# A change to a kernel

A Trainium2 kernel in raw Bass. Each change is traced through the code before it is run; then its result is given, and at the end why.

## The inputs

From the reference program:

~~~python
D_MODEL = 1024
BATCH = 1
SEQ = 512
DEPTH = 2
HEAD_DIM = 64
NSA_Q_HEADS = 6
NSA_KV_HEADS = 2
NSA_HPG = NSA_Q_HEADS // NSA_KV_HEADS
NSA_WIDTH = NSA_Q_HEADS * HEAD_DIM
N_BRANCH = 3
NSA_KV_COLS = N_BRANCH * 2 * NSA_KV_HEADS * HEAD_DIM
CMP_BLOCK = 32
CMP_STRIDE = 16
CMP_HIDDEN = 64
SEL_BLOCK = 64
SEL_TOP_N = 16
WINDOW = 512
FORCE_SCORE = 1.0e4
GLA_HEADS = 6
GLA_DK = 32
GLA_DV = 64
GLA_WIDTH = GLA_HEADS * GLA_DV
GLA_GATE_RANK = 16
GLA_GATE_NORM = 16.0
GLA_CHUNK = 64
POOL_WINDOWS = (2, 4, 8, 16)
POOL_GROUPS = 4
POOL_GROUP = 64
POOL_WIDTH = POOL_GROUPS * POOL_GROUP
MIX_WIDTH = NSA_WIDTH + GLA_WIDTH + POOL_WIDTH
SPLIT_SIZES = (NSA_WIDTH, NSA_KV_COLS, NSA_Q_HEADS * N_BRANCH,
               GLA_HEADS * GLA_DK, GLA_HEADS * GLA_DK, GLA_WIDTH, GLA_GATE_RANK, GLA_WIDTH,
               POOL_WIDTH)
P_IN = sum(SPLIT_SIZES)
D_FF = 4 * D_MODEL
ROPE_THETA = 500000.0
ROPE_DIM = HEAD_DIM // 4
Q_BLOCK = 128
SEL_Q_BLOCK = 32
LN_EPS = 1e-5
NA_QC = 16
def setup_inputs(seed=0):
    out = dict(first_inputs(seed))
    for name, value in second_inputs(seed + 1).items():
        if name != "x":
            out[name + "_2"] = value
    return out
def setup_inputs(seed=0):
    import zlib
    import numpy as np
    out = dict(_drawn_inputs(seed))
    spreads = {}
    factors = {'cmp_pos': 8.815,
     'gla_w_gate2': 2.931,
     'gla_b_gate': 8.0,
     'gla_norm_g': 22.282,
     'pool_scale': 25.904,
     'b_sink_2': 8.0}
    for name, (base, spread) in spreads.items():
        noise = np.random.default_rng([zlib.crc32(name.encode()), seed]).standard_normal(out[name].shape)
        drawn = base * np.exp(spread * noise) if base else spread * noise
        out[name] = __import__('jax').numpy.asarray(drawn.astype(out[name].dtype))
    for name, factor in factors.items():
        out[name] = (out[name] * factor).astype(out[name].dtype)
    return out
~~~

## The kernel

This version passes the check below. Parts that the changes do not touch are left out, as marked.

~~~python
from contextlib import ExitStack, contextmanager
import numpy as np
import concourse.bass as bass
from concourse import mybir
F32 = mybir.dt.float32
F32R = mybir.dt.float32r
ALU = mybir.AluOpType
ACT = mybir.ActivationFunctionType
AX = mybir.AxisListType
P = 128
S = 512
D = 1024
DC = D // P
QT = S // P
UNIT = 1024
DEPTH = 2
ALPHA = (2 * DEPTH) ** 0.25
# ... lines 18 to 24 left out
N_PROJ = 21
# ... lines 26 to 28 left out
V_LN = 0
V_RMS = 64
# ... lines 31 to 58 left out
    122: [("read_out", 1)], 123: [("read", 2)], 125: [("silu", 2)], 127: [("read_copy", 2)], 129: [("read_sq", 2)],
    132: [("read_norm", 2)], 135: [("read_out", 2)], 138: [("pools", 0)], 144: [("scores", 0)],
    147: [("values_in", 0)], 149: [("exps", (0, i)) for i in range(5)], 150: [("scores", 1)], 153: [("norm", 0)],
    155: [("values_in", 1)]}
# ... lines 63 to 70 stand in the diff
    return (0, 1, 4, 5, 7)[i] if i < 5 else (i + 1) % 2
def banks_embed(i):
    return (5, 0, 1, 4, 6, 5, 0, 1)[i]
EMB_BANKS = ((6, 7, 5, 0), (1, 4, 6, 7))
def together(width, lag=None):
# ... lines 76 to 78 left out
            order += [(t, k) for t in range(width)]
        if lag is not None and k >= lag:
            order.append((width, k - lag))
# ... lines 82 to 91 stand in the diff
    at, due = 0, []
    n = yield
    while True:
        out_ = []
        for _ in range(n):
            if at < n_tiles * 8 + 8 * part:
# ... lines 98 to 101 left out
                if at <= n_tiles * 8:
                    m, kc = order[at - 1] if at <= len(order) else divmod(at - 1, 8)
                    if kc == 7:
                        out_.append(("unit", m))
                        if turned(m):
                            due.append((m, at + (12 if at <= len(order) else 3)))
                else:
                    b = at - n_tiles * 8
                    if b % 8 == 0:
                        out_.append(("unit", n_tiles + b // 8 - 1))
# ... lines 112 to 117 left out
    at = moved = 0
# ... lines 119 to 125 left out
        for _ in range(n):
# ... lines 127 to 222 left out
class Count:
    def __init__(self, eng):
        self.eng, self.n, self.loops, self.homes = eng, {}, [], []
    def start(self, route):
        self.route, self.i = route, 0
        self.homes = []
    def peek(self):
        return self.route(self.i)
    def at(self, name, back=0, div=1, mult=1):
        v = (self.n.get(name, 0) // div - back) * mult
        for i, per in self.loops:
            k = per.get(name, 0) // div * mult
            if k:
                v = i * k + v
        return v
    def tick(self, name, k=1):
        self.n[name] = self.n.get(name, 0) + k
    def next_tile(self):
        self.b = b = self.peek()
        self.i += 1
        self.tick("tile")
        self.tick(f"used{b}")
        self.homes.append((b, self.n[f"used{b}"]))
        return b
    def skip_tiles(self, n):
        for _ in range(n):
            self.next_tile()
    def wait(self, sem, k=1):
        self.tick(sem.name, k)
        self.eng.wait_ge(sem, self.at(sem.name))
    @contextmanager
    def loop(self, rounds, **per):
        if rounds == 1:
            yield 0
            return
        start = dict(self.n)
        with self.eng.Fori(0, rounds) as i:
            self.loops.append((i, per))
            yield i
            self.loops.pop()
        did = {k: v - start.get(k, 0) for k, v in self.n.items() if v != start.get(k, 0)}
        assert did == per, f"one round adds {did}"
        for k, v in per.items():
            self.n[k] += v * (rounds - 1)
def build(nc, stream, x_t, p_t, small, vecs, tab1, tab_a, tab_b, consts, out):
    n_units = stream.shape[0]
    with ExitStack() as ctx:
        place = [16512]
        def at(name, shape, dt=F32, offset=None):
            size = int(np.prod(shape[1:])) * 4
            if offset is None:
                offset = place[0]
                place[0] += (size + 31) // 32 * 32
            return nc.alloc_sbuf_tensor_at(name, shape, dt, offset=offset)
        def sem(name):
            s = ctx.enter_context(nc.semaphore(name))
            return s
# ... lines 280 to 289 left out
        sq = [at(f"sq{i}", [P, S]) for i in range(2)]
        tmp = [at(f"tmp{i}", [P, S]) for i in range(2)]
        prod = [at(f"prod{i}", [P, S]) for i in range(2)]
        acc = at("acc", [P, S])
        rs = at("rs", [P, S])
        rs_in = at("rs_in", [P, S])
        ident = at("ident", [P, P])
        ones = at("ones", [P, P])
        vec = at("vec", [P, V_N])
        mix_at = place[0]
        mid = at("mid", [P, FF2C, 2, S], F32R)
# ... lines 301 to 361 left out
        bank = [ctx.enter_context(nc.psum_tensor(f"bank{i}", [P, S], F32)) for i in range(8)]
        raw_in = [sem(f"raw_in{i}") for i in range(4)]
        apart_in = sem("apart_in")
        hi_done = sem("hi_done")
        split_done = sem("split_done")
        unit_done = sem("unit_done")
        bank_free = [sem(f"bank_free{i}") for i in range(8)]
        relu_done = sem("relu_done")
        mid_hi, mid_ready = sem("mid_hi"), sem("mid_ready")
        sq_done, acc_done = sem("sq_done"), sem("acc_done")
# ... lines 372 to 377 stand in the diff
        part_made, h_ready = sem("part_made"), sem("h_ready")
        consts_in = sem("consts_in")
        h_in = [sem(f"h_in{i}") for i in range(4)]
# ... lines 381 to 440 left out
        def _(sp):
            c = Count(sp)
            for n in range(n_units):
# ... lines 444 to 448 left out
                if n >= 4:
                    held = max(u for u in range(n) if u not in APART and in_ring(u) == in_ring(n) - 4)
                    sp.wait_ge(unit_done, held + 1)
# ... lines 452 to 457 left out
        def _(pool):
            c = Count(pool)
            pool.dma_start(ident[:, :], consts[0]).then_inc(consts_in, 16)
            pool.dma_start(ones[:, :], consts[1]).then_inc(consts_in, 16)
# ... lines 462 to 465 left out
            def acc_read():
                k = c.n.get("stats", 0)
                if k:
                    pool.wait_ge(stat_done, k)
                c.tick("stats")
            def square_sums():
                acc_read()
                c.wait(pre_done)
                pool.memset(acc[:, :], 0.0).then_inc(acc_done, 1)
                c.wait(acc_done)
                for m in range(DC - 1):
                    c.wait(sq_done)
                    pool.tensor_tensor(acc[:, :], acc[:, :], sq[m % 2][:, :], ALU.add).then_inc(acc_done, 1)
                    c.wait(acc_done)
                c.tick("sq_done")
            def z_sums():
                acc_read()
                for m in range(DC - 1):
                    b = c.next_tile()
                    if m == 0:
                        pool.wait_ge(bank_free[b], c.at(f"used{b}"))
                    if m:
                        pool.wait_ge(bank_free[b], c.at(f"used{b}"))
                        pool.tensor_tensor(acc[:, :], h[:, 0, :] if m == 1 else acc[:, :], h[:, m, :],
# ... lines 490 to 495 stand in the diff
            def window_sums(k):
                a, b = acc[:, :], rs_in[:, :]
                src = proj[:, PU + k, :]
                cur, nxt, w, res = src, a, 1, {}
                for _ in range(2 + 2 * k):
                    pool.tensor_copy(nxt[:, 0:w], cur[:, 0:w])
                    link(pool.tensor_tensor(nxt[:, w:S], cur[:, w:S], cur[:, 0:S - w], ALU.add))
# ... lines 503 to 505 left out
                for e in range(2):
                    r = slice(e * HD, e * HD + HD)
                    ins = pool.tensor_tensor(win[r, :], res[(2, 4, 8, 16)[2 * k + e]][r, :],
                                             tb1[r, T_ICNT + k * S:T_ICNT + k * S + S], ALU.mult)
                link(ins)
                pool.tensor_tensor(src, win[:, :], src, ALU.subtract).then_inc(pooled, 1)
                c.wait(pooled)
            def first_mixers(order):
                c.start(banks_first)
                for stage, k in plan_n(order):
                    if stage == "unit" and k < N_PROJ:
                        b = c.next_tile()
                        if k in ROPED:
                            pool.wait_ge(bank_free[b], c.at(f"used{b}"))
# ... lines 520 to 523 left out
                            pool.tensor_tensor(ap, ap, rt, ALU.add).then_inc(rope_done, 1)
                        elif PU <= ORDER[k] < PU + 2:
                            pool.wait_ge(bank_free[b], c.at(f"used{b}"))
                            window_sums(ORDER[k] - PU)
                    elif stage == "part":
                        c.next_tile()
            def after(units_):
                pool.wait_ge(unit_done, units_)
            ffn, ple = 2 * FF2C + 3 * DC, 2 + DC
            u = 0
            for layer in range(DEPTH):
                if layer:
                    after(u)
                else:
                    pool.wait_ge(raw_in[1], 16)
                pool.dma_start(sm[:, SM_G2:], small[layer, :, SM_G2:]).then_inc(g2_in, 16)
                pool.dma_start(sm[:, 0:SM_G2], small[layer, :, 0:SM_G2]).then_inc(sm_in, 16)
                pool.dma_start(tb1[:, :], tab1).then_inc(tab_in, 16)
# ... lines 542 to 550 stand in the diff
                pool.wait_ge(bank_free[c.b], c.at(f"used{c.b}"))
                link(pool.tensor_tensor(rt, rt, sin, ALU.mult))
                pool.tensor_tensor(ap, ap, rt, ALU.add).then_inc(rotated, 1)
                c.tick("rope")
            def ropes_a():
                c.start(banks_mixer)
                for stage, k in plan_a():
                    if stage == "unit" and k < A_NEED:
                        c.next_tile()
                        if k % A_TILES < A_QK:
                            rope(aq[k // A_TILES % 2][:, k % A_TILES, :], tba[:, A_SIN:A_SIN + S])
                    elif stage == "part":
                        c.next_tile()
            def ropes_b():
                c.start(banks_mixer)
                for stage, k in plan_b():
                    if stage == "unit" and k < len(B_TILES):
                        c.next_tile()
# ... lines 569 to 572 left out
            for layer in range(DEPTH):
# ... lines 574 to 589 left out
                pool.wait_ge(sq_used, DC * (2 * DEPTH + 4 * layer + 3))
# ... lines 591 to 600 left out
        def _(pe):
# ... lines 602 to 607 left out
            def free_tile():
                b = c.next_tile()
                if c.n[f"used{b}"] > 1:
                    pe.wait_ge(bank_free[b], c.at(f"used{b}", back=1))
                return bank[b][:, :]
            def unit(dst, src, chunks, start, stop, ready=None):
                pe.wait_ge(split_done, c.at("unit") + 1)
                for j, kc in enumerate(chunks):
                    if ready is not None:
                        c.wait(ready)
                    mm = piece(dst, c.n.get("unit", 0), kc % 8 * P, src, kc, start and j == 0,
                               stop and j == len(chunks) - 1)
                mm.then_inc(unit_done, 1)
                c.tick("unit")
# ... lines 622 to 625 left out
            def tiles_of(n, src, spread=(range(8),), ready=None):
                for k in range(4):
                    tile(src, spread, *((ready,) if k == 0 else ()))
                with c.loop(n // 4 - 1, unit=4 * len(spread), **TILES4):
                    for k in range(4):
                        tile(src, spread)
            def first_tiles(order, summed=True, before=None):
                u, dst = c.n["unit"], {}
                for t, kc in order:
                    if t == 0:
                        if kc == 7 and summed:
                            pre_sum()
                        c.wait(x_ready)
                    if kc == 0:
                        if before is not None:
                            before(t)
                        dst[t] = free_tile()
                        pe.wait_ge(split_done, u + t + 1)
                    mm = piece(dst[t], u + t, kc * P, x, kc, kc == 0, kc == 7)
                    if kc == 7:
                        mm.then_inc(unit_done, 1)
                        c.tick("unit")
            def read_all():
                pe.wait_ge(bank_free[c.b], c.at(f"used{c.b}"))
                if c.n.get("pairs", 0):
                    pe.wait_ge(ot_ready, c.n["pairs"])
            def stat(added, n, last, made=None):
                c.wait(added, n)
                pe.matmul(bank[2][:, :], ones[:, :], acc[:, :], start=True, stop=False)
                if made is None:
                    read_all()
                else:
                    c.wait(made, DC)
                pe.matmul(bank[2][:, :], ones[:, :], last, start=False, stop=True).then_inc(stat_done, 1)
            def stat_z():
                stat(z_added, DC - 2, h[:, DC - 1, :])
            def stat_sq():
                stat(acc_done, DC, sq[1][:, :], sq_done)
            def stat_chunks():
                for k in range(DC):
                    c.wait(sq_made)
# ... lines 667 to 672 stand in the diff
                pe.matmul(bank[3][:, :], ones[:, :], acc[:, :], start=True, stop=True).then_inc(pre_done, 1)
            def turn(groups, banks=(4, 5)):
                for g in groups:
# ... lines 676 to 678 left out
                    for i, (dst, src) in enumerate(g):
# ... lines 680 to 682 left out
            def ds():
                for n in range(8):
                    t, half = n // 2, n % 2
                    r = slice(half * 64, half * 64 + 64)
                    for hh in range(6):
                        gi, q = hh // 4, hh % 4
                        mm = pe.matmul(bank[(2, 3, 6, 7)[half * 2 + gi]][q * 32:q * 32 + 32, n // 2 * HD:n // 2 * HD + HD],
# ... lines 690 to 713 left out
            def evicted(k):
                b, used = c.homes[k]
                if c.n[f"used{b}"] == used:
                    pe.wait_ge(bank_free[b], used)
# ... lines 718 to 813 left out
            def dense_n(layer, n, order):
# ... lines 815 to 832 left out
                if m < N_PROJ and j == 7 or m >= N_PROJ and n % 8 == 7:
                    mm.then_inc(unit_done, 1)
# ... lines 835 to 839 left out
            def rest_n(layer):
                for m in range(DC):
                    dst = free_tile()
                    for j in range(DC - N_PART):
                        kc, at_ = MIXED[N_PART + j], m * (DC - N_PART) + j
                        if at_ % 8 == 0:
                            pe.wait_ge(split_done, c.at("unit") + 1)
# ... lines 847 to 849 left out
                        if at_ % 8 == 7:
                            mm.then_inc(unit_done, 1)
# ... lines 852 to 855 left out
            for layer in range(DEPTH):
# ... lines 857 to 859 left out
                for stage, k in plan_n(order):
# ... lines 861 to 885 left out
                    elif stage == "read_norm":
# ... lines 887 to 889 left out
                        pe.matmul(bank[6][:, :], tb1[:, T_B64:T_B64 + P], sq[0][:, :], start=True, stop=True).then_inc(go_stat, 1)
# ... lines 891 to 902 left out
                    elif stage == "values":
                        values(layer, k)
                c.tick("pairs", 3)
# ... lines 906 to 925 stand in the diff
                for k in range(4):
                    tile(x)
                with c.loop(FF2C // 2 - 2, unit=4, **TILES4):
                    for k in range(4):
                        tile(x)
                tiles_of(8, mid, (range(0, 8), range(8, 16), range(16, FF2C)), ready=mid_ready)
            def dense(n, n_tiles, part, o, outs0):
                m, kc = BY_THREE[n] if n < len(BY_THREE) else divmod(n, 8)
# ... lines 934 to 939 left out
                if kc == 0:
                    free_tile()
# ... lines 942 to 950 left out
                if own and kc == 7 or not own and n % 8 == 7:
                    mm.then_inc(unit_done, 1)
# ... lines 953 to 955 left out
            def rest(part, n_chunks, o, outs0):
                for m in range(DC):
                    dst = free_tile()
                    for kc in range(part, n_chunks):
                        at_ = m * (n_chunks - part) + kc - part
                        if at_ % 8 == 0:
                            pe.wait_ge(split_done, c.at("unit") + 1)
# ... lines 963 to 965 left out
                    if at_ % 8 == 7:
                        mm.then_inc(unit_done, 1)
# ... lines 968 to 1078 left out
            for layer in range(DEPTH):
# ... lines 1080 to 1088 left out
                for n in range(2):
                    pe.wait_ge(split_done, c.n["unit"] + 1)
                    for j, b in enumerate(EMB_BANKS[n]):
                        pe.wait_ge(bank_free[b], c.n[f"used{b}"])
# ... lines 1093 to 1098 left out
                        else:
                            mm.then_inc(unit_done, 1)
# ... lines 1101 to 1104 left out
                first_tiles(GATED, before=lambda t: pe.wait_ge(emb_read, 8 * layer + 3 + t))
# ... lines 1106 to 1110 left out
        def _(act):
            c = Count(act)
            def split(k=1):
                for _ in range(k):
                    n = c.n.get("split", 0)
                    if n < n_units:
                        if n in APART:
                            c.wait(apart_in, 16)
                        else:
                            act.wait_ge(raw_in[in_ring(n) % 4], c.at("ring", back=-1, div=4, mult=16))
                            c.tick("ring")
                        act.activation(wh[n % 4][:, :], raw_of(n)[:, :], ACT.Copy).then_inc(hi_done, 1)
                        c.tick("split")
            def split_after(d, counts):
                split(counts[d] if d < len(counts) else 1)
# ... lines 1126 to 1128 left out
            def rstd(src, e, dst=rs):
                link(act.activation(dst[:, :], src, ACT.Ln, bias=eps[:, e:e + 1]))
                act.activation(dst[:, :], dst[:, :], ACT.Exp, scale=-0.5).then_inc(rstd_ready, 1)
            def square(k):
                n = c.n.get("sqm", 0)
                if n >= 2:
# ... lines 1135 to 1147 stand in the diff
                    if to_x:
                        act.activation(x[:, k, 0, :], prod[k % 2][:, :], ACT.Identity, bias=bias)
                        c.tick("affine")
# ... lines 1151 to 1156 stand in the diff
                square(k)
                if k == 1:
                    split()
            def unit_over():
                if c.n.get("begun", 0):
                    c.n["begun"] -= 1
# ... lines 1163 to 1171 stand in the diff
            def rms_pre(g, then=None):
                for k in range(DC):
                    pre_chunk(g, k, h_ready)
# ... lines 1175 to 1177 left out
            def rms_post():
                c.wait(stat_done)
                rstd(bank[2][:, :], 1)
            def tile_square(n):
                for k in range(n):
                    c.wait(unit_done)
                    if k < n - 1:
                        split()
                square_of(bank[c.next_tile()][:, :])
                split()
            def square_of(src):
                k = c.n.get("sqs", 0)
                act.wait_ge(acc_done, c.at("acc") + 1)
                act.activation(sq[k % 2][:, :], src, ACT.Square).then_inc(sq_done, 1)
# ... lines 1192 to 1207 left out
            for layer in range(DEPTH):
# ... lines 1209 to 1249 left out
                for stage, k in plan_n(BY_TWO if layer else []):
                    if stage == "unit":
                        c.wait(unit_done)
# ... lines 1253 to 1274 left out
                    elif stage == "read_sq":
                        c.wait(go_copied)
                        act.activation(sq[0][:, :], tmp[0][:, :], ACT.Square).then_inc(go_sq, 1)
# ... lines 1278 to 1301 left out
                        act.wait_ge(o_done, 12 * layer + 4 * k + 4)
                        act.activation(x[:, k, 0, :], bank[7][:, :], ACT.Copy).then_inc(ot_hi, 1)
                for k in range(DC - N_PART):
# ... lines 1305 to 1330 stand in the diff
                def two(i, counts=()):
                    for k in range(2):
                        unit_over()
                        b = c.next_tile()
                        split_after(2 * k, counts)
                        act.wait_ge(bank_free[b], c.at(f"used{b}"))
                        act.activation(tmp[k][:, :], tmp[k][:, :], ACT.Silu).then_inc(gate_made, 1)
                        c.wait(unit_done)
                        c.next_tile()
                        split_after(2 * k + 1, counts)
                        c.wait(pair_made)
                        act.activation(mid[:, i * 2 + k, 0, :], prod[k][:, :], ACT.Copy).then_inc(mid_hi, 1)
                c.start(banks_gated)
                two(0, AFTER_NORM)
                two(1)
                with c.loop(FF2C // 2 - 2, split=4, ring=4, unit_done=4, pair_made=2, **TILES4) as i:
# ... lines 1347 to 1356 left out
            def rest(n_units):
                for m in range(DC):
                    b = c.next_tile()
                    ended = (m + 1) * n_units % 8 == 0
                    if ended:
                        c.wait(unit_done)
                    act.wait_ge(bank_free[b], c.at(f"used{b}"))
# ... lines 1364 to 1436 left out
            for layer in range(DEPTH):
# ... lines 1438 to 1450 left out
                def emb_out(n, j):
                    if j < 3:
                        act.wait_ge(emb_made, 6 * layer + 3 * n + j + 1)
                    else:
                        c.wait(unit_done)
# ... lines 1456 to 1466 left out
                for k in range(DC):
# ... lines 1468 to 1470 left out
                    act.wait_ge(bank_free[b], c.at(f"used{b}"))
                    act.activation(tmp[k % 2][:, :], tmp[k % 2][:, :], ACT.Sigmoid).then_inc(gate_made, 1)
# ... lines 1473 to 1477 left out
                if layer < DEPTH - 1:
                    rms_pre(g + 64)
        @block.vector
        def _(dve):
            c = Count(dve)
            def split(k=1):
                for _ in range(k):
                    n = c.n.get("hi_done", 0)
                    if n < n_units:
                        c.wait(hi_done)
                        dve.tensor_tensor(low_of(n)[:, :], raw_of(n)[:, :], wh[n % 4][:, :].bitcast(F32),
                                          ALU.subtract).then_inc(split_done, 1)
            def split_after(d, counts):
                split(counts[d] if d < len(counts) else 1)
            def link(ins):
                ins.then_inc(dve_step, 1)
                c.wait(dve_step)
            def free(ins):
                ins.then_inc(bank_free[c.next_tile()], 1)
# ... lines 1497 to 1511 stand in the diff
                                             ALU.mult, ALU.mult).then_inc(normed, 1)
                scaled(0)
                scaled(1)
                for k in range(DC):
                    if k + 2 < DC:
# ... lines 1517 to 1526 stand in the diff
                                         x[:, k, 0, :].bitcast(F32), ALU.mult, ALU.subtract).then_inc(x_ready, 1)
                if k:
                    both = 2 if k == 1 else 1
                    c.wait(sq_made, both)
                    dve.tensor_tensor(acc[:, :], sq[0][:, :] if k == 1 else acc[:, :], sq[k % 2][:, :],
                                      ALU.add).then_inc(sq_used, both)
                    c.wait(sq_used, both)
                if k == 1:
                    split()
            def residual(g, pre=None, then=None):
                c.wait(rstd_ready)
                def part(k):
                    dve.scalar_tensor_tensor(prod[k % 2][:, :], y[:, k, :], vec[:, g + k:g + k + 1], rs[:, :],
                                             ALU.mult, ALU.mult).then_inc(part_made, 1)
                def add(k):
                    c.wait(part_made)
                    dve.tensor_tensor(h[:, k, :], h[:, k, :], prod[k % 2][:, :], ALU.add).then_inc(h_ready, 1)
                part(0)
                add(0)
# ... lines 1546 to 1557 left out
            def unit_over():
                if c.n.get("begun", 0):
                    c.n["begun"] -= 1
                else:
                    c.wait(unit_done)
            def begin():
                c.wait(unit_done)
                split()
                c.tick("begun")
                c.wait(rstd_ready)
# ... lines 1568 to 1570 left out
            def copy_tile_sq(dst, n):
                for k in range(n):
                    c.wait(unit_done)
# ... lines 1574 to 1583 left out
            def gate_sum(layer, i):
# ... lines 1585 to 1591 left out
                dve.tensor_tensor_scan(gt[0][0:w, i, :], tb1[0:w, T_RESET:T_RESET + S], tmp[i][0:w, :], 0.0,
                                       ALU.mult, ALU.add).then_inc(gk_done, 1)
            def settled():
                dve.wait_ge(bank_free[c.b], c.at(f"used{c.b}"))
            def decay(i):
# ... lines 1597 to 1605 left out
                dve.tensor_tensor(b3, last, b3, ALU.subtract).then_inc(gk_done, 1)
            def end(i):
                w, kc = ((128, GK), (64, GKX))[i]
                c.wait(gla_exp)
                ins = dve.tensor_tensor(proj[0:w, kc, :], proj[0:w, kc, :], gt[0][0:w, i, :], ALU.mult)
# ... lines 1611 to 1614 left out
            def states():
                link(dve.memset(st_gla[:, 0, :, :], 0.0))
                c.wait(ds_done)
                for n in range(7):
                    for gi, w in enumerate((128, 64)):
                        ins = dve.scalar_tensor_tensor(
# ... lines 1621 to 1625 left out
            def inside(t):
                c.wait(am_done)
                for hh in range(6):
                    ins = dve.scalar_tensor_tensor(
# ... lines 1630 to 1674 left out
            def read_copy():
                c.wait(go_done)
                dve.tensor_copy(tmp[0][0:64, :], bank[2][0:64, :])
                dve.tensor_copy(tmp[0][64:128, :], bank[3][64:128, :]).then_inc(go_copied, 1)
            def read_out(layer, cc):
# ... lines 1680 to 1684 left out
                dve.tensor_tensor(proj[:, GO + cc, :], tmp[1][:, :], prod[0][:, :], ALU.mult).then_inc(go_out, 1)
                c.wait(go_out)
            def scores(layer, s):
# ... lines 1688 to 1693 left out
                for b in range(2):
                    for g in range(2):
                        dve.tensor_tensor_reduce(
                            out=sc1[s % 2][:, g, b, 0:n], in0=bank[2 + 2 * b + g][:, 0:n], in1=caus, scale=1.0,
                            scalar=-3.0e38, op0=ALU.add, op1=ALU.max, accum_out=mx1[:, s % 3, g, b:b + 1]).then_inc(score_read, 1)
                        c.wait(score_read)
                dve.tensor_scalar(nm1[:, s % 3, :, :], mx1[:, s % 3, :, :], -0.125, None, ALU.mult).then_inc(max_ready, 1)
                if t == 0:
                    for g in range(2):
                        dve.tensor_tensor(scc[:, g, :], bank[4 + g][:, P:2 * P], tb1[:, T_CMP:T_CMP + P],
                                          ALU.add).then_inc(score_read, 1)
# ... lines 1705 to 1709 left out
                    dve.tensor_tensor(four, four, top, ALU.subtract).then_inc(cmax_ready, 1)
# ... lines 1711 to 1750 left out
            for layer in range(DEPTH):
                c.start(banks_first)
                for stage, k in plan_n(BY_TWO if layer else []):
                    if stage == "unit":
                        c.wait(unit_done)
# ... lines 1756 to 1809 left out
                    elif stage == "out_lo":
                        c.wait(ot_hi)
                        dve.tensor_tensor(x[:, k, 1, :], bank[7][:, :], x[:, k, 0, :].bitcast(F32),
                                          ALU.subtract).then_inc(ot_ready, 1)
                for m in range(DC):
                    blocks_ = range(m * (DC - N_PART), (m + 1) * (DC - N_PART))
                    ended = any(at_ % 8 == 7 for at_ in blocks_)
                    if ended:
                        c.wait(unit_done)
                    if blocks_[-1] % 8 != 7:
                        c.wait(part_done)
                    b = bank[c.peek()]
# ... lines 1822 to 1852 stand in the diff
                        scale_tile(tmp[k][:, :])
                        split_after(2 * k, counts)
                        scale_tile(prod[k][:, :])
                        split_after(2 * k + 1, counts)
                        dve.wait_ge(bank_free[c.b], c.at(f"used{c.b}"))
                        c.wait(gate_made)
                        dve.tensor_tensor(prod[k][:, :], tmp[k][:, :], prod[k][:, :], ALU.mult).then_inc(pair_made, 1)
                        c.wait(mid_hi)
                        lo_of(mid[:, i * 2 + k, 1, :], prod[k][:, :], mid[:, i * 2 + k, 0, :], mid_ready)
                c.start(banks_gated)
                two(0, AFTER_NORM)
                two(1)
                with c.loop(FF2C // 2 - 2, hi_done=4, unit_done=4, mid_hi=2, gate_made=2, **{"made mid_ready": 2}, **TILES4) as i:
# ... lines 1866 to 1870 left out
                with c.loop(2, hi_done=12, unit_done=12, sq_done=4, **TILES4) as i:
# ... lines 1872 to 1889 left out
            def rest(n_units):
                for m in range(DC):
                    if (m + 1) * n_units % 8:
                        c.wait(part_done)
                    else:
                        c.wait(unit_done)
# ... lines 1896 to 1899 left out
            def out_low(dst, src, hi, n):
                dve.wait_ge(o_hi, n + 1)
                dve.tensor_tensor(dst, src, hi.bitcast(F32), ALU.subtract).then_inc(o_lo, 1)
# ... lines 1903 to 2008 left out
            for layer in range(DEPTH):
# ... lines 2010 to 2020 left out
                def emb_splits(k):
                    if k in (2, 4):
                        c.wait(unit_done)
# ... lines 2024 to 2027 left out
                for k in range(DC):
# ... lines 2029 to 2032 left out
                    dve.tensor_tensor(y[:, k, :], tmp[k % 2][:, :], emb[:, k, :], ALU.mult).then_inc(sig_done, 1)
# ... lines 2034 to 2099 left out
        for half in range(2):
# ... lines 2101 to 2182 left out
~~~

## The check

Each version is built for the chip and then run in the instruction-level simulator with its race detector on. The run must end, and the outputs must be finite and agree with the reference within bounds. A version can fail by a data race, a semaphore race, a deadlock, NaN or inf, wrong values, a read of memory that it has not written, or a refusal by the build. The simulator fills memory that was never written with NaN and refuses most reads of bytes that still belong to an earlier tile.

## Change 1, to the kernel above

~~~diff
--- before.py
+++ after.py
@@ -63,8 +63,6 @@
 TILES4 = dict(tile=4, used0=1, used1=1, used4=1, used5=1)
 def banks_first(i):
     return (0, 1, 4)[i] if i < 3 else (i + 1) % 2
-def banks_up(i):
-    return (0, 1, 4, 5)[i % 4]
 def banks_gated(i):
     return (0, 1, 4, 5, 6, 0, 1, 4)[i] if i < 8 else (5, 0, 1, 4)[i % 4]
 def banks_mixer(i):
@@ -82,10 +80,10 @@
     return order
 BY_TWO, BY_THREE, GATED = together(2), together(3, 2), together(3, 4)
 AFTER_NORM, AFTER_EMBED = (0, 1, 0), (1, 1, 0, 1, 0)
-SECTIONS = [N_PROJ + DC + 8 * DC] * DEPTH
+SECTIONS = [N_PROJ + DC, 8 * DC] * DEPTH
 for mixer_units in (40, 20):
     SECTIONS += [2 * FF2C + 3 * DC, mixer_units, 2 * FF2C + 3 * DC, 2 + DC]
-APART = [sum(SECTIONS[:i]) + (6 if SECTIONS[i] == 2 + DC else 4) for i in range(DEPTH, len(SECTIONS))]
+APART = [sum(SECTIONS[:i]) + (6 if n == 2 + DC else 4) for i, n in enumerate(SECTIONS) if n != N_PROJ + DC]
 def in_ring(n):
     return n - sum(u < n for u in APART)
 def woven(n_tiles, part, turned, order):
@@ -372,6 +370,8 @@
         z_added = sem("z_added")
         gate_made, pair_made = sem("gate_made"), sem("pair_made")
         stat_done, pre_done = sem("stat_done"), sem("pre_done")
+        shift_made, shifted, moved_sq, spread_done, spread_made = (
+            sem("shift_made"), sem("shifted"), sem("moved_sq"), sem("spread_done"), sem("spread_made"))
         centred, sq_made, sq_used = sem("centred"), sem("sq_made"), sem("sq_used")
         rstd_ready, normed, affine = sem("rstd_ready"), sem("normed"), sem("affine")
         x_hi, x_ready = sem("x_hi"), sem("x_ready")
@@ -490,6 +490,30 @@
                                            ALU.add).then_inc(z_added, 1)
                         c.wait(z_added)
                 c.next_tile()
+            def moved_sums():
+                acc_read()
+                def add(m, first):
+                    pool.tensor_tensor(acc[:, :], h[:, 0, :] if first else acc[:, :], h[:, m, :], ALU.add).then_inc(z_added, 1)
+                    c.wait(z_added)
+                homes = [c.next_tile() for _ in range(DC)]
+                used = [u for _, u in c.homes[-DC:]]
+                for m in range(4):
+                    pool.wait_ge(bank_free[homes[m]], used[m])
+                    if m:
+                        add(m, m == 1)
+                c.wait(shift_made)
+                c.wait(shifted, DC)
+                for m in range(DC - 1):
+                    if m >= 5:
+                        pool.wait_ge(bank_free[homes[m]], used[m])
+                    c.wait(sq_made)
+                    if m:
+                        add(m, m == 1)
+                        pool.tensor_tensor(rs_in[:, :], sq[0][:, :] if m == 1 else rs_in[:, :], sq[m % 2][:, :],
+                                           ALU.add).then_inc(sq_used, 2 if m == 1 else 1)
+                        c.wait(sq_used, 2 if m == 1 else 1)
+                c.tick("sq_made")
+                c.tick("sq_used")
             def link(ins):
                 ins.then_inc(pool_step, 1)
                 c.wait(pool_step)
@@ -542,9 +566,11 @@
                 u += N_PROJ + DC + 8 * DC
                 first_mixers(BY_TWO if layer else [])
                 z_sums()
-                c.start(banks_up)
+                c.tick("sq_made", DC)
+                c.tick("sq_used", DC)
+                c.start(banks_gated)
                 c.skip_tiles(16 + DC + 16)
-                z_sums()
+                moved_sums()
             def rope(ap, sin):
                 k = c.n.get("rope", 0)
                 rt = prod[k % 2][:, :]
@@ -667,6 +693,25 @@
                     pe.matmul(bank[3][:, :], ones[:, :], sq[k % 2][:, :], start=k == 0,
                               stop=k == DC - 1).then_inc(sq_used, 1)
                 c.tick("sq_used", DC)
+            def last_tiles():
+                for m in range(DC):
+                    dst = free_tile()
+                    unit(dst, mid, range(0, 8), True, False, ready=mid_ready if m == 0 else None)
+                    if m == DC - 1:
+                        c.wait(shifted, DC)
+                        c.wait(z_added, DC - 2)
+                        pe.matmul(bank[2][:, :], ones[:, :], acc[:, :], start=True, stop=False)
+                        c.wait(sq_used, DC - 1)
+                        pe.matmul(bank[3][:, :], ones[:, :], rs_in[:, :], start=True, stop=False)
+                    unit(dst, mid, range(8, 16), False, True, ready=mid_ready if m == 0 else None)
+                    if m == 4:
+                        c.wait(z_added, 3)
+                        pe.matmul(bank[2][:, :], ones[:, :], acc[:, :], start=True, stop=True).then_inc(shift_made, 1)
+                read_all()
+                pe.matmul(bank[2][:, :], ones[:, :], h[:, DC - 1, :], start=False, stop=True).then_inc(stat_done, 1)
+                c.wait(sq_made, DC)
+                pe.matmul(bank[3][:, :], ones[:, :], sq[1][:, :], start=False, stop=True).then_inc(spread_done, 1)
+                c.tick("sq_used")
             def pre_sum():
                 c.tick("sq_made", DC)
                 c.wait(sq_used, DC)
@@ -906,20 +951,19 @@
                 rest_n(layer)
                 stat_z()
                 stat_chunks()
-                c.start(banks_up)
+                c.start(banks_gated)
                 for half in range(2):
                     if half == 0:
-                        first_tiles(BY_TWO, summed=False)
-                        for k in range(2):
+                        first_tiles(BY_THREE, summed=False)
+                        for k in range(4):
                             tile(x)
-                        with c.loop(3, unit=4, **TILES4):
+                        with c.loop(2, unit=4, **TILES4):
                             for k in range(4):
                                 tile(x)
+                        tiles_of(8, mid, (range(0, 8), range(8, 16)), ready=mid_ready)
                     else:
                         tiles_of(16, x)
-                    tiles_of(8, mid, (range(0, 8), range(8, 16)), ready=mid_ready)
-                stat_z()
-                stat_chunks()
+                        last_tiles()
             def ffn2():
                 c.start(banks_gated)
                 first_tiles(BY_THREE)
@@ -1135,13 +1179,21 @@
                     act.wait_ge(sq_used, n - 1)
                 act.activation(sq[k % 2][:, :], h[:, k, :], ACT.Square).then_inc(sq_made, 1)
                 c.tick("sqm")
-            def layer_norm(g, b, to_x, after=None):
+            def spread():
                 c.tick("stat_done")
                 for k in range(DC):
                     c.wait(centred)
                     square(k)
                 c.wait(sq_used, DC)
                 rstd(bank[3][:, :], 0)
+            def moved_spread():
+                c.wait(stat_done)
+                act.activation(tmp[0][:, :], bank[2][:, :], ACT.Square).then_inc(moved_sq, 1)
+                c.wait(spread_made)
+                rstd(rs[:, :], 0)
+                c.tick("sq_used", DC)
+                c.tick("centred", DC)
+            def layer_norm(g, b, to_x, after=None, wide=False):
                 for k in range(DC):
                     c.wait(normed)
                     bias = vec[:, b + k:b + k + 1]
@@ -1151,6 +1203,14 @@
                     act.activation(h[:, k, :], prod[k % 2][:, :], ACT.Identity, bias=bias).then_inc(affine, 1)
                     if after is not None:
                         after(k)
+                    if wide and k == 1:
+                        split()
+                if wide:
+                    begin()
+            def begin():
+                c.wait(unit_done)
+                split()
+                c.tick("begun")
             def pre_chunk(g, k, ready):
                 c.wait(ready)
                 act.activation(x[:, k, 0, :], h[:, k, :], ACT.Copy, scale=vec[:, g + k:g + k + 1]).then_inc(x_hi, 1)
@@ -1163,9 +1223,7 @@
                 else:
                     c.wait(unit_done)
             def pre_rstd():
-                c.wait(unit_done)
-                split()
-                c.tick("begun")
+                begin()
                 c.tick("sq_used", DC)
                 c.wait(pre_done)
                 rstd(bank[3][:, :], 1, rs_in)
@@ -1305,26 +1363,45 @@
                     c.wait(unit_done)
                     split()
                 c.skip_tiles(DC)
-                layer_norm(V_LN + 32 * layer, V_LN + 32 * layer + 8, True)
-                def up4(i):
+                spread()
+                layer_norm(V_LN + 32 * layer, V_LN + 32 * layer + 8, True, wide=True)
+                def up4(i, counts=()):
                     for k in range(4):
-                        c.wait(unit_done)
+                        unit_over()
                         b = c.next_tile()
                         act.activation(tmp[k % 2][:, :], bank[b][:, :], ACT.Relu).then_inc(relu_done, 1)
-                        split()
+                        split_after(k, counts)
                         act.wait_ge(bank_free[b], c.at(f"used{b}"))
                         act.activation(mid[:, i * 4 + k, 0, :], prod[k % 2][:, :], ACT.Copy).then_inc(mid_hi, 1)
-                c.start(banks_up)
-                for half in range(2):
-                    up4(0)
-                    with c.loop(3, split=4, ring=4, unit_done=4, **TILES4) as i:
-                        up4(i + 1)
-                    with c.loop(2, split=8, ring=8, unit_done=8, **TILES4):
-                        for k in range(4):
-                            for _ in range(2):
-                                c.wait(unit_done)
-                                split()
-                            c.next_tile()
+                c.start(banks_gated)
+                up4(0, AFTER_NORM)
+                up4(1)
+                with c.loop(2, split=4, ring=4, unit_done=4, **TILES4) as i:
+                    up4(i + 2)
+                with c.loop(2, split=8, ring=8, unit_done=8, **TILES4):
+                    for k in range(4):
+                        for _ in range(2):
+                            c.wait(unit_done)
+                            split()
+                        c.next_tile()
+                up4(0)
+                with c.loop(3, split=4, ring=4, unit_done=4, **TILES4) as i:
+                    up4(i + 1)
+                for m in range(DC):
+                    c.wait(unit_done)
+                    split()
+                    c.wait(unit_done)
+                    b = c.next_tile()
+                    if m >= 5:
+                        act.wait_ge(bank_free[b], c.at(f"used{b}"))
+                        square(m)
+                    split()
+                    if m == 4:
+                        for k in range(5):
+                            c.wait(shifted)
+                            square(k)
+                        c.tick("shifted", DC - 5)
+                moved_spread()
                 layer_norm(V_LN + 32 * layer + 16, V_LN + 32 * layer + 24, layer == 0,
                            None if layer == 0 else lambda k: pre_chunk(V_RMS, k, affine))
             def ffn2(embed=False):
@@ -1497,15 +1574,26 @@
             def lo_of(dst, src, hi, done):
                 dve.tensor_tensor(dst, src, hi.bitcast(F32), ALU.subtract).then_inc(done, 1)
                 c.tick(f"made {done.name}")
-            def layer_norm(g, to_x, after=None):
+            def layer_norm(g, to_x, after=None, wide=False, moved=False):
+                def centre(k):
+                    dve.tensor_tensor(h[:, k, :], h[:, k, :], bank[2][:, :], ALU.subtract).then_inc(centred, 1)
                 c.wait(stat_done)
-                for k in range(DC):
-                    dve.tensor_tensor(h[:, k, :], h[:, k, :], bank[2][:, :], ALU.subtract).then_inc(centred, 1)
-                c.wait(centred, DC)
+                for k in range(2 if moved else DC):
+                    centre(k)
+                if moved:
+                    c.wait(moved_sq)
+                    c.wait(spread_done)
+                    dve.tensor_tensor(rs[:, :], bank[3][:, :], tmp[0][:, :], ALU.subtract).then_inc(spread_made, 1)
+                    centre(2)
+                    centre(3)
+                else:
+                    c.wait(centred, DC)
                 c.tick("sq_made", DC)
                 c.tick("sq_used", DC)
                 c.wait(rstd_ready)
                 def scaled(k):
+                    if moved:
+                        c.wait(centred)
                     if k >= 2:
                         c.wait(affine)
                     dve.scalar_tensor_tensor(prod[k % 2][:, :], h[:, k, :], vec[:, g + k:g + k + 1], rs[:, :],
@@ -1517,10 +1605,18 @@
                         scaled(k + 2)
                     else:
                         c.wait(affine)
+                    if moved and k + 4 < DC:
+                        centre(k + 4)
                     if to_x:
                         lo_of(x[:, k, 1, :], h[:, k, :], x[:, k, 0, :], x_ready)
                     elif after is not None:
                         after(k)
+                    if wide and k == 1:
+                        split()
+                if wide:
+                    c.wait(unit_done)
+                    split()
+                    c.tick("begun")
             def low_part(g, k):
                 c.wait(x_hi)
                 dve.scalar_tensor_tensor(x[:, k, 1, :], h[:, k, :], vec[:, g + k:g + k + 1],
@@ -1822,31 +1918,49 @@
                     free(dve.tensor_tensor(h[:, m, :], h[:, m, :], b[:, :], ALU.add))
                     if ended:
                         split()
-                layer_norm(V_LN + 32 * layer, True)
-                def up4(i):
+                layer_norm(V_LN + 32 * layer, True, wide=True)
+                def up4(i, counts=()):
                     for k in range(4):
-                        c.wait(unit_done)
+                        unit_over()
                         c.wait(relu_done)
                         b = bank[c.peek()]
                         free(dve.tensor_tensor(prod[k % 2][:, :], tmp[k % 2][:, :], b[:, :], ALU.mult))
-                        split()
+                        split_after(k, counts)
                         c.wait(mid_hi)
                         lo_of(mid[:, i * 4 + k, 1, :], prod[k % 2][:, :], mid[:, i * 4 + k, 0, :], mid_ready)
-                c.start(banks_up)
-                for half in range(2):
-                    up4(0)
-                    with c.loop(3, hi_done=4, unit_done=4, relu_done=4, mid_hi=4, **{"made mid_ready": 4}, **TILES4) as i:
-                        up4(i + 1)
-                    with c.loop(2, hi_done=8, unit_done=8, **TILES4) as i:
-                        for k in range(4):
-                            c.wait(unit_done)
-                            split()
-                            c.wait(unit_done)
-                            b = bank[c.peek()]
-                            hm = h[:, i * 4 + k, :]
-                            free(dve.scalar_tensor_tensor(hm, hm, ALPHA if half == 0 else 1.0, b[:, :], ALU.mult, ALU.add))
-                            split()
-                layer_norm(V_LN + 32 * layer + 16, layer == 0, lambda k: low_part(V_RMS, k))
+                c.start(banks_gated)
+                UP = dict(hi_done=4, unit_done=4, relu_done=4, mid_hi=4, **{"made mid_ready": 4}, **TILES4)
+                up4(0, AFTER_NORM)
+                up4(1)
+                with c.loop(2, **UP) as i:
+                    up4(i + 2)
+                with c.loop(2, hi_done=8, unit_done=8, **TILES4) as i:
+                    for k in range(4):
+                        c.wait(unit_done)
+                        split()
+                        c.wait(unit_done)
+                        b = bank[c.peek()]
+                        hm = h[:, i * 4 + k, :]
+                        free(dve.scalar_tensor_tensor(hm, hm, ALPHA, b[:, :], ALU.mult, ALU.add))
+                        split()
+                up4(0)
+                with c.loop(3, **UP) as i:
+                    up4(i + 1)
+                for m in range(DC):
+                    c.wait(unit_done)
+                    split()
+                    c.wait(unit_done)
+                    b = bank[c.peek()]
+                    free(dve.tensor_tensor(h[:, m, :], h[:, m, :], b[:, :], ALU.add))
+                    split()
+                    if m == 4:
+                        c.wait(shift_made)
+                        settled()
+                        for k in range(DC):
+                            dve.scalar_tensor_tensor(h[:, k, :], bank[2][:, :], -2.0, h[:, k, :],
+                                                     ALU.mult, ALU.add).then_inc(shifted, 1)
+                        c.wait(shifted, DC)
+                layer_norm(V_LN + 32 * layer + 16, layer == 0, lambda k: low_part(V_RMS, k), moved=True)
             def ffn2(embed=False):
                 def two(i, counts=()):
                     for k in range(2):
~~~

### Trace

1. Hunks in order.
 - `banks_up` is removed. `SECTIONS` splits 93 units into 29 and 64, and `APART` adds the 64-unit sections.
 - Semaphores `shift_made, shifted, moved_sq, spread_done, spread_made` are added.
 - Pool gains `moved_sums` (`acc`, `rs_in`, `z_added`, `sq_used`), ticks `sq_made`/`sq_used` by DC, and moves to `banks_gated`.
 - PE gains `last_tiles` (banks 2 and 3). The first half uses `BY_THREE`, and the second half ends in `last_tiles`.
 - ACT: `layer_norm` is split into `spread`/`moved_spread`. `wide` and `begin` are added, and `up4` takes counts.
 - DVE: `layer_norm` takes `wide`/`moved`, and the loop over chunks writes `shifted`.

2. Do the splits around the wide norm still add up? Extra splits come from `if wide and k == 1: split()` and from `begin`, two in all. `up4(0, AFTER_NORM)` then does 0, 1, 0, 1. That is 4 for 4 tiles, on ACT and DVE alike. `begun` is 1, so the first `unit_over` skips its wait. Closed.

3. Do tiles match?
 - PE: 3 in `first_tiles(BY_THREE)` (`together(3, 2)`) plus one lagged, so 4. Then 4, 2·4, 8, 16 and 8 give 48.
 - ACT: 4+4+8+8+4+12+8 = 48. DVE is the same.
 - Pool: 40 skipped plus 8 = 48.
 - From i = 8 the route repeats over (5, 0, 1, 4), as `TILES4` needs. Each loop starts at i ≥ 8.
 Closed.

4. The shift.
 - Pool waits for homes 0..3 and adds at m = 1, 2, 3, so `z_added` rises by 3 and `acc` holds h0..h3.
 - PE, after tile 4, does `c.wait(z_added, 3)` and a matmul into bank 2 with `shift_made`.
 - DVE at m == 4 waits `shift_made` and subtracts 2·bank2 from all 8 chunks.
 Is it wrong to shift chunks 5..7 before their last addition? No. The addition is linear, and every chunk gets the same constant per column, which a norm removes. Closed.

5. Can PE hang inside tile 7?
 - It waits `shifted` 8, which DVE gives after tile 4.
 - It then waits `z_added` 6 more. Pool adds for m = 1..6, and home 6 is freed by DVE at m = 6. Pool gives 3+6 = 9 and PE waits 3+6.
 - It waits `sq_used` 7 more. Pool gives 2 at m = 1 and 1 at each of m = 2..6, which is 7.
 - ACT's last square, `square(7)`, needs tile 7 itself, but PE waits for that only after the tile's second unit.
 Layer 0 does not hang here.

6. Buffers.
 - `acc` is rewritten only after `c.wait(shift_made)`, so PE has read it.
 - Bank 2 is restarted at tile 7 after `shifted` 8, so DVE's reads are done.
 - `rs_in` is first written at m == 1 from `sq[0]` and `sq[1]`; PE reads it after `sq_used`.
 - `rs` is written by DVE, then read by ACT after `spread_made`.
 - Centring h0 after `stat_done` follows Pool's and ACT's reads through `z_added` and `sq_used`. PE's read of h7 precedes `stat_done`.
 Closed.

7. Does ACT overwrite `sq` too early in layer 0? `square` waits `sq_used >= n - 1`, n being 8..15. For k = 2, n = 10, so it waits 9. Pool's first sum takes the semaphore from 8 to 10, after reading both buffers. For k = 7, n = 15, so it waits 14. Pool's m = 5 gives 14, having read `sq[1]`. Closed.

8. Bank 2 after `stat_done`: DVE runs `centre(0)` and `centre(1)` reading `bank[2]`, while ACT runs `act.activation(tmp[0][:, :], bank[2][:, :], ACT.Square)`. Both are gated only by `stat_done`, so the two reads are not ordered. The Trainium skill's PSUM page says two engines on one bank and quadrant collide, reads against reads included. That is a real hazard on silicon. Whether the simulator's detector reports two reads is not settled by the printed lines. The reads do not change bytes, and no write to bank 2 is near. It stays a possible finding.

9. Who increments `sq_used` for the eighth square? Normal norm: `stat_chunks` does `.then_inc(sq_used, 1)` for k = 0..7, so 8. Moved norm: Pool's loop is `for m in range(DC - 1)`, with 2+5 = 7. The eighth is read by PE: `pe.matmul(bank[3][:, :], ones[:, :], sq[1][:, :], start=False, stop=True).then_inc(spread_done, 1)`, followed by `c.tick("sq_used")`. The tick changes only the Python count. The only increment on that matmul is `spread_done`. ACT's and DVE's `c.tick("sq_used", DC)` and Pool's final `c.tick("sq_used")` are likewise only counts. So the semaphore gains 7 while every engine counts 8.

10. Run the values.
 - Layer 0, first norm: real 8, counted 8.
 - Layer 0, moved norm: real 15, counted 16.
 - Layer 0 takes no `pre_chunk` (`None if layer == 0`), so no square comes between.
 - Layer 1, first norm: ACT `square(0)` has n = 16 and waits 15, which is met. PE then gives 16 and so on. `square(7)` has n = 23 and waits 22; real is 15+7 = 22, met. PE's last matmul makes it 23.
 - ACT in `spread` then runs `c.wait(sq_used, DC)`. Its count goes 16 → 24, so it waits `sq_used >= 24`. Real is 23.

11. Could something else supply the missing one? The next printed incrementers are Pool in `moved_sums`, PE's `stat_chunks` and DVE's `low_part`. All come after the second feed-forward half of layer 1. That half needs `rstd_ready` on DVE, hence x, hence ACT past this wait. DVE sits at `c.wait(rstd_ready)` and PE at `c.wait(x_ready)`. Pool waits for bank releases that PE never causes. Nothing breaks the ring. The unchanged `pool.wait_ge(sq_used, DC * (2 * DEPTH + 4 * layer + 3))` also assumes 8 for each of the four early norms, which agrees with the missing unit being a fault.

12. Remaining places.
 - DVE's `centred` waits run one per `scaled`, and `centre(k + 4)` is issued at k = 0..3, before `scaled(4..7)` at k = 2..5. Increments total 8, and ACT ticks DC.
 - Variance is bank 3 minus mean squared, which is right if `ones` carries 1/D. Its contents are not shown.
 - The apart buffer's address is in left-out lines.

13. Weighing. The missing `sq_used` increment stops ACT in layer 1 on every schedule, 23 against 24. The double read of bank 2 in layer 0 comes earlier, but is a fault only if the check counts read against read. The forecast is a hang at ACT's `c.wait(sq_used, DC)` in layer 1's `spread`, with the bank conflict as the lesser alternative.

Verdict before the run: it deadlocks (chance of passing: 4 in 100).

### Result

The version failed with a data race.

~~~text
PsumBankConflict: PSUM bank conflict (core 0): DVE READ(bank2) and the earlier Activation READ(bank2) both use PSUM bank 2, partitions 0-31, and nothing orders them: the earlier instruction is Activation instruction #335 and engine DVE is only synchronized with Activation instructions through #334.
Prior Instruction I-15899 : ACT Activation wait:S[stat_done]>=2 out=[dt.float32@tmp0_68_set:[[512, 128], [1, 512]]] in=[dt.float32@bank2_set:[[512, 128], [1, 512]], 0, 1, 0] func=ActivationFunctionType.Square  update:S[moved_sq]++1
Current Instruction I-19919 : DVE TensorTensor wait:S[stat_done]>=2 out=[dt.float32@h_49_set:[[4096, 128], [1, 512]]] in=[dt.float32@h_49_set:[[4096, 128], [1, 512]], dt.float32@bank2_set:[[512, 128], [1, 512]]] op=AluOpType.subtract  update:S[centred]++1
~~~

## Trying a fix

Step 8 found this read pair: DVE's first `centred` subtract reads bank 2 beside Activation #335, the Square updating `moved_sq`, both only behind `stat_done>=2`. DVE must take `moved_sq` before `centre(0)`. Step 9's shortfall, 7 `sq_used` increments for 8 counted, needs PE's last matmul to supply the eighth.

~~~diff
--- before.py
+++ after.py
@@ -371,6 +371,6 @@
         gate_made, pair_made = sem("gate_made"), sem("pair_made")
         stat_done, pre_done = sem("stat_done"), sem("pre_done")
-        shift_made, shifted, moved_sq, spread_done, spread_made = (
-            sem("shift_made"), sem("shifted"), sem("moved_sq"), sem("spread_done"), sem("spread_made"))
+        shift_made, shifted, moved_sq, spread_made = (
+            sem("shift_made"), sem("shifted"), sem("moved_sq"), sem("spread_made"))
         centred, sq_made, sq_used = sem("centred"), sem("sq_made"), sem("sq_used")
         rstd_ready, normed, affine = sem("rstd_ready"), sem("normed"), sem("affine")
@@ -711,5 +711,5 @@
                 pe.matmul(bank[2][:, :], ones[:, :], h[:, DC - 1, :], start=False, stop=True).then_inc(stat_done, 1)
                 c.wait(sq_made, DC)
-                pe.matmul(bank[3][:, :], ones[:, :], sq[1][:, :], start=False, stop=True).then_inc(spread_done, 1)
+                pe.matmul(bank[3][:, :], ones[:, :], sq[1][:, :], start=False, stop=True).then_inc(sq_used, 1)
                 c.tick("sq_used")
             def pre_sum():
@@ -1579,9 +1579,10 @@
                     dve.tensor_tensor(h[:, k, :], h[:, k, :], bank[2][:, :], ALU.subtract).then_inc(centred, 1)
                 c.wait(stat_done)
+                if moved:
+                    c.wait(moved_sq)
                 for k in range(2 if moved else DC):
                     centre(k)
                 if moved:
-                    c.wait(moved_sq)
-                    c.wait(spread_done)
+                    c.wait(sq_used, DC)
                     dve.tensor_tensor(rs[:, :], bank[3][:, :], tmp[0][:, :], ALU.subtract).then_inc(spread_made, 1)
                     centre(2)
@@ -1589,6 +1590,6 @@
                 else:
                     c.wait(centred, DC)
+                    c.tick("sq_used", DC)
                 c.tick("sq_made", DC)
-                c.tick("sq_used", DC)
                 c.wait(rstd_ready)
                 def scaled(k):
~~~

`moved_sq` puts every centring read of bank 2 after ACT's Square. PE's eighth `sq_used` comes after its wait for Pool's seven, so the total is 16 after layer 0's moved norm and 24 where layer 1's `spread` waits. DVE waits for the same total in place of `spread_done`, and its count still rises by 8 per norm. No cycle arises, since ACT's Square needs only `stat_done`. The remaining risk is an unseen address of the added apart unit, or numerical bounds. Chance of passing: 80 in 100.

The patched version passed the check.

The pass confirms that the patched version has no unordered pair at bank 2 in the simulator; it was not run on a chip. The patch cures the fault. It gives up the overlap of `centre(0)` and `centre(1)` with ACT's Square. Both could also stand after the `spread_made` subtraction, which already needs `moved_sq`. The `sq_used` hunks were not run alone, so the pass does not prove that they were needed.

## Why change 1 failed

The rule that decides the case is in the Trainium skill's PSUM page: two different engines that access one bank and quadrant at the same time collide, read against read included.

In the passing kernel's layer norm ACT only ticked `stat_done` and waited for `centred`, and DVE alone read bank 2.

A chip could be harmed as well wherever the two reads overlap in time: the page measures `PSUM_COLLISION` and mostly wrong data for colliding reads. This kernel was not run on a chip.

The trace in hindsight. Step 8 found the exact pair, then left it as possible: "Whether the simulator's detector reports two reads is not settled". It assumed that unchanged bytes might excuse the pair, although the page it cited counts reads against reads. Step 13 then ranked this layer 0 conflict below a layer 1 hang. The shared gate leaves the reads unordered on every schedule, and the conflict is met first.

The missing increment of steps 9 and 10 recounts correctly on the printed lines. That hang was not run, since the conflict stopped the version earlier. The patched version does not have it, because PE's last matmul there increments `sq_used`.

Step 11 wrongly lists `stat_chunks` among incrementers that come later; its layer 1 call comes before the wait, and step 10 had already counted it. `moved_sums` also does not come after the second half: it raises `sq_used` inside it, during the last tiles, which is still behind ACT's wait, so the conclusion stands.

To carry over. When a change gives a second engine an access to a PSUM bank, check that semaphores order it against the other engine's accesses to that bank and quadrant, reads against reads included. A shared wait on the producer does not order the two readers.
